# A change to a kernel

A Trainium2 kernel in raw Bass. Each change is traced through the code before it is run; then its result is given, and at the end why.

## The inputs

From the reference program:

~~~python
D_MODEL = 1024
BATCH = 1
SEQ = 2048
DEPTH = 1
PL_DIM = 256
MIX_WIDTH = D_MODEL
DIFF_WIDTH = MIX_WIDTH // 2
RWKV_WIDTH = MIX_WIDTH - DIFF_WIDTH
DIFF_HEAD_DIM = 64
DIFF_HEADS = DIFF_WIDTH // (2 * DIFF_HEAD_DIM)
RWKV_HEAD = 64
RWKV_HEADS = RWKV_WIDTH // RWKV_HEAD
D_DECAY_LORA = 64
D_AAA_LORA = 64
D_GATE_LORA = 160
IN_COLS = 3 * DIFF_WIDTH + 3 * RWKV_WIDTH
ROPE_THETA = 10000.0
Q_BLOCK = 128
NORM_EPS = 1e-6
SUBLN_EPS = 1e-5
GN_EPS = 64e-5
N_GROUPS = 4
EXPERTS_PER_GROUP = 8
N_EXPERTS = N_GROUPS * EXPERTS_PER_GROUP
TOP_K = 2
D_EXPERT = 512
MOE_BLOCK = 128
MAX_POS_OFFSET = 1024
kernel_name = "hymba_diffattn_rwkv7_hmoe_block"
~~~

The reference program's inputs, by name, type and shape:

~~~text
x: float32 [1, 2048, 1024]
p: float32 [1, 1, 2048, 256]
positions: int32 [1, 2048]
attn_norm_g: float32 [1, 1024]
w_in: float32 [1, 1024, 3072]
q_norm_g: float32 [1, 64]
k_norm_g: float32 [1, 64]
lambda_q1: float32 [1, 64]
lambda_k1: float32 [1, 64]
lambda_q2: float32 [1, 64]
lambda_k2: float32 [1, 64]
diff_out_g: float32 [1, 128]
mu_rkv: float32 [1, 3, 512]
mu_wag: float32 [1, 3, 1024]
w0: float32 [1, 512]
w_lora_a: float32 [1, 1024, 64]
w_lora_b: float32 [1, 64, 512]
a0: float32 [1, 512]
a_lora_a: float32 [1, 1024, 64]
a_lora_b: float32 [1, 64, 512]
g_lora_a: float32 [1, 1024, 160]
g_lora_b: float32 [1, 160, 512]
k_k: float32 [1, 512]
k_a: float32 [1, 512]
r_k: float32 [1, 8, 64]
gn_w: float32 [1, 512]
gn_b: float32 [1, 512]
w_out: float32 [1, 1024, 1024]
moe_norm_g: float32 [1, 1024]
w_group: float32 [1, 1024, 4]
w_expert_router: float32 [1, 4, 1024, 8]
w_gate: float32 [1, 32, 1024, 512]
w_up: float32 [1, 32, 1024, 512]
w_down: float32 [1, 32, 512, 1024]
w_pl: float32 [1, 256, 1024]
pl_norm_g: float32 [1, 1024]
pl_gate_norm_g: float32 [1, 1024]
w_pl_gate: float32 [1, 1024, 1024]
~~~

## The kernel

This version passes the check below. Parts that the changes do not touch are left out, as marked.

~~~python
import math
from contextlib import ExitStack, nullcontext
import numpy as np
import concourse.bass as bass
from concourse import mybir
F32 = mybir.dt.float32
I32 = mybir.dt.int32
BF16 = mybir.dt.bfloat16
U32 = mybir.dt.uint32
ALU = mybir.AluOpType
ACT = mybir.ActivationFunctionType
AX = mybir.AxisListType
P = 128
# ... lines 14 to 17 left out
RW = 512
# ... lines 19 to 21 left out
DH = 64
# ... lines 23 to 25 left out
BANK = 512
# ... lines 27 to 34 left out
def phase_project(nc, t, ident):
    with ExitStack() as ctx:
        sb = lambda n, s, d=F32: ctx.enter_context(nc.sbuf_tensor(n, s, d))
        sems = []
        def sem(name):
            sems.append(t["semctx"].enter_context(nc.semaphore(name)))
            return sems[-1]
# ... lines 42 to 48 left out
        bias = sb("lora_bias", [P, 2, RW])
# ... lines 50 to 54 left out
        pw = sb("rsqrt_consts", [P, 4, 16])
# ... lines 56 to 58 left out
        qk = sb("qk_stage", [P, 2, BANK])
        stage = [qk[:, 0, :], qk[:, 1, :]] + [sb(f"z_stage{c}", [P, BANK])[:] for c in range(2, 9)]
# ... lines 61 to 75 left out
        ps = lambda n, s: ctx.enter_context(nc.psum_tensor(n, s, F32))
        pT = ps("p_hT", [P, 2, BANK])
        pZ = ps("p_z", [P, 3, BANK])
        pL = ps("p_l1", [P, BANK])
        pLT = ps("p_l1T", [P, BANK])
# ... lines 81 to 95 left out
        def _(sp):
# ... lines 97 to 110 left out
            sp.dma_start(bias[:, 0, :], t["w0"].partition_broadcast(P)).then_inc(s_par, 16)
            sp.dma_start(bias[:, 1, :], t["a0"].partition_broadcast(P)).then_inc(s_par, 16)
            for c in range(6):
                sp.dma_start(w_sb[:, :, c * BANK:(c + 1) * BANK],
                             t["w_in"][:, c * BANK:(c + 1) * BANK].rearrange("(k p) n -> p k n", p=P)).then_inc(w_in[c], 16)
            def tile(i, j, s, last, load):
# ... lines 117 to 119 left out
                for c in range(2, 9):
                    if c == 2:
                        dst = t["v"][bass.ds(i * P, P), :]
                    elif c < 6:
                        dst = t["zr"][bass.ds(i * P + 1, P), (c - 3) * BANK:(c - 2) * BANK]
                    else:
                        dst = t["lo"][c - 6, bass.ds(i * P, P), :]
                    sp.wait_ge(staged[c], i + 1)
                    sp.dma_start(dst, stage[c]).then_inc(out_dma[c], 16)
                for n, name, rdy, out in ((0, "qT", qkTa, qT_out), (4, "kT", qkTd, kT_out)):
# ... lines 130 to 143 left out
        def _(pool):
            for n, v in enumerate((1.0 / D, 1.0 / DH, NORM_EPS, -0.5)):
                pool.memset(pw[:, n, :], v)
# ... lines 147 to 151 left out
            def rsqrt(out, sums, mean):
                n = out.shape[1]
                pool.tensor_tensor(ms[:, 0:n], sums, pw[:, mean, 0:n], ALU.mult)
                pool.drain()
                pool.tensor_tensor(ms[:, 0:n], ms[:, 0:n], pw[:, 2, 0:n], ALU.add)
                pool.drain()
                return pool.tensor_tensor(out, ms[:, 0:n], pw[:, 3, 0:n], ALU.pow)
# ... lines 159 to 169 left out
        def _(act):
            def square(i, jj, s):
                act.wait_ge(x_in[s], 16 * jj + 16)
                nc.scalar.activation(hn[s][:], x_sb[s][:], ACT.Square, accum_out=ss[:, s:s + 1]).then_inc(ss_done, 1)
            def copy_hT(i, s):
                act.wait_ge(hT_psum, i + 1)
                nc.scalar.copy(hT[s][:, 0:4, 1:P + 1], pT[:, 0, :].rearrange("p (k n) -> p k n", k=4))
# ... lines 177 to 184 left out
            nc.scalar.activation(cos_t[:], turns, ACT.Sin, bias=half_pi[:], scale=-1.0).then_inc(s_trig, 1)
            square(0, 0, 0)
            copy_hT(0, 0)
            def tile(i, j, s, last):
# ... lines 189 to 207 left out
                nc.scalar.activation(qn[:].rearrange("p g d -> p (g d)"), qk[:].rearrange("p a n -> p (a n)"),
                                     ACT.Square).then_inc(sq_done, 1)
# ... lines 210 to 218 left out
                nc.scalar.copy(qkT[:, 0:4, :], pT[:, 0, :].rearrange("p (k n) -> p k n", k=4)).then_inc(qkTa, 1)
            two_by_two(act, TILES, tile)
        @block.vector
        def _(dve):
# ... lines 223 to 231 left out
            nc.vector.tensor_scalar(turns, turns, ROUND, None, ALU.subtract)
# ... lines 233 to 244 left out
            nc.vector.tensor_tensor(wl[:, :, 0, :], wl[:, :, 0, :], wl[:, :, 1, :], ALU.subtract).then_inc(s_wl_rdy, 1)
# ... lines 246 to 255 left out
            def copy_hT(i, s):
                dve.wait_ge(hT_psum, i + 1)
                nc.vector.tensor_copy(hT[s][:, 4:8, 1:P + 1], pT[:, 1, :].rearrange("p (k n) -> p k n", k=4))
# ... lines 259 to 261 left out
            def tile(i, j, s, last):
                if not last:
                    make_hn(i + 1, j + s, 1 - s)
                def evac(c):
# ... lines 266 to 273 left out
                    else:
                        nc.vector.tensor_tensor(stage[c], pZ[:, c % 3, :], bias[:, c - 6, :], ALU.add).then_inc(ev[c], 1)
# ... lines 276 to 282 left out
                nc.vector.tensor_reduce(qss[:], qn[:], AX.X, ALU.add).then_inc(qss_done, 1)
# ... lines 284 to 291 left out
                half = [P, 32, DH // 2]
                c_t = cos_t[:, bass.ds(i, 1), :].broadcast_to(half)
                s_t = sin_t[:, bass.ds(i, 1), :].broadcast_to(half)
# ... lines 295 to 298 left out
                nc.vector.tensor_tensor(qn[:, :, 0:h], by_cos[:, :, 0:h], by_sin[:, :, h:DH], ALU.subtract)
# ... lines 300 to 305 left out
                nc.vector.tensor_copy(qkT[:, 4:8, :], pT[:, 1, :].rearrange("p (k n) -> p k n", k=4)).then_inc(qkTd, 1)
            two_by_two(dve, TILES, tile)
        @block.tensor
        def _(pe):
            def transposes(i, s, first=1):
# ... lines 311 to 313 left out
                for k in range(KD):
                    last = nc.tensor.transpose(pT[:, k // 4, (k % 4) * P:(k % 4 + 1) * P], hn[s][:, k * P:(k + 1) * P], ident[:])
# ... lines 316 to 319 left out
            def tile(i, j, s, last_tile):
# ... lines 321 to 333 left out
                def chunk(c):
                    pe.wait_ge(w_in[c], 16)
                    free_bank(c)
                    for k in range(KD):
                        last = nc.tensor.matmul(pZ[:, c % 3, :], hT[s][:, k, 1:P + 1], w_sb[:, k, c * BANK:(c + 1) * BANK],
# ... lines 339 to 363 left out
                for g in range(8):
                    last = nc.tensor.transpose(pT[:, g // 4, (g % 4) * P:(g % 4 + 1) * P],
# ... lines 366 to 373 left out
        zero = ctx.enter_context(nc.sbuf_tensor("zero_row", [1, QKV], F32))
        block = ctx.enter_context(nc.Block())
        @block.gpsimd
        def _(pool):
            pool.memset(zero[:], 0.0)
            pool.memset(ident[:], 0.0)
            pool.drain()
            pool.affine_select(out=ident[:], in_=ident[:], compare_op=ALU.not_equal, fill=1.0, base=0,
                               pattern=[[-1, P]], channel_multiplier=1).then_inc(s_id, 1)
            pool.drain()
            pool.dma_start(t["zr"][0:1, :], zero[:]).then_inc(s_z, 16)
            pool.wait_ge(s_z, 16)
            pool.wait_ge(s_id, 1)
HEADS = 4
# ... lines 388 to 406 stand in the diff
        ps = lambda n, s: ctx.enter_context(nc.psum_tensor(n, s, F32))
        kT = sb("kT_all", [P, HEADS, TILES, P]); qT = sb("qT_all", [P, HEADS, TILES, P])
# ... lines 409 to 439 stand in the diff
                return t[name][a * P:b * P, h * P:(h + 1) * P].rearrange("(t p) n -> p t n", p=P)
            def load(h, a, b):
                n = part(h, a)
                sp.dma_start(kT[:, h, a:b, :], rows_of("kT", h, a, b)).then_inc(k_in[n], 16)
                sp.dma_start(qT[:, h, a:b, :], rows_of("qT", h, a, b)).then_inc(k_in[n], 16)
                sp.dma_start(v[:, h, a:b, :], rows_of("v", h, a, b)).then_inc(v_in[n], 16)
            load(0, 0, 4)
            for k, name in enumerate(("lambda_q1", "lambda_k1", "lambda_q2", "lambda_k2")):
                sp.dma_start(lp[:, k, :], t[name].partition_broadcast(P)).then_inc(par_in, 16)
            sp.dma_start(og[:], t["diff_out_g"].partition_broadcast(P)).then_inc(par_in, 16)
            for a in range(4, TILES, 4):
                load(0, a, a + 4)
            for h in range(1, HEADS):
                load(h, 0, TILES)
            for g in range(G):
                sp.wait_ge(o_done, g + 1)
                sp.dma_start(t["mix"][ROW[g] * P:(ROW[g] + 1) * P, HEAD[g] * P:(HEAD[g] + 1) * P], o_st[g % 2][:]).then_inc(o_out[g % 2], 16)
            for s in spent:
                sp.sem_clear(s)
            for s in range(2):
                sp.wait_ge(o_out[s], 16 * (G // 2))
        @block.gpsimd
        def _(pool):
            for n, c in enumerate((1.0 / P, SUBLN_EPS, -0.5)):
                pool.memset(pw[:, n:n + 1], c)
            pool.memset(mask[:], 0.0)
            pool.drain()
# ... lines 467 to 495 stand in the diff
                if n >= 2:
                    act.wait_ge(pv_done, n - 1)
# ... lines 498 to 537 stand in the diff
            dve.wait_ge(consts, 1)
            nc.vector.tensor_copy(mask_h[:], mask[:])
# ... lines 540 to 546 stand in the diff
            nc.vector.tensor_tensor(lamn[:], lexp[:, 1:2], lexp[:, 0:1], ALU.subtract)
# ... lines 548 to 642 stand in the diff
                if n >= 1:
                    pe.wait_ge(Tc_done, n)
                for b in range(U[g][u] // P):
                    last = nc.tensor.transpose(pT[:, b * P:(b + 1) * P], prob[g % 2][0][:, u * BANK + b * P:u * BANK + (b + 1) * P], ident[:])
                last.then_inc(T_done, 1)
            def values(g, u):
                n = UNIT0[g] + u
                if u == 0:
                    pe.wait_ge(v_in[part(HEAD[g], ROW[g])], 16)
                    if g >= 1:
                        pe.wait_ge(on_done, g)
                pe.wait_ge(Tc_done, n + 1)
                for b in range(U[g][u] // P):
                    kb = 4 * u + b
# ... lines 657 to 676 stand in the diff
GN_EPS = 64e-5
LEVELS = (1, 2, 4, 8, 16, 32)
class Events:
    def __init__(self, sem, names):
        self.sem, self.at = sem, {n: k + 1 for k, n in enumerate(names)}
        assert len(self.at) == len(names)
        self.n, self.seen = len(names), 0
    def value(self, name, step):
        return self.nth(self.at[name], step)
    def nth(self, k, step):
        return step * self.n + (self.n + k)
    def in_order(self, name):
        assert self.at[name] == self.seen % self.n + 1, (name, self.seen % self.n)
# ... lines 690 to 705 left out
CHUNKS = (slice(0, CK), slice(CK, 2 * CK))
def phase_rwkv(nc, t, ident):
    with ExitStack() as ctx:
        sb = lambda n, s, d=F32: ctx.enter_context(nc.sbuf_tensor(n, s, d))
        sem = lambda n: t["semctx"].enter_context(nc.semaphore(n))
# ... lines 711 to 725 left out
        TT = two("c_TT", [P, HV, CK]); X = sb("c_X", [P, HV, CK])
        WU = sb("c_WU", [P, HV, 2, DH]); RpT = sb("c_RpT", [P, 4, P]); Y0 = sb("c_Y0", [P, RW])
        MT = sb("c_MT", [P, 2, 4, DH]); NN = sb("c_NN", [P, 2, 4, DH]); St = sb("c_Stmp", [P, 4, DH])
        S = [two(f"c_S{k}", [P, 4, DH]) for k in range(2)]
# ... lines 730 to 733 left out
        ps = ctx.enter_context(nc.psum_tensor("p_ring", [P, 8, BANK], F32))
        z_in = [sem(f"C_z_in{k}") for k in range(2)]; g_in = [sem(f"C_g_in{k}") for k in range(2)]; par = sem("C_params"); o_out = sem("C_out")
# ... lines 736 to 739 left out
        def bank(name):
            return ps[:, MAIN_JOBS.index(name) % BANKS, :] if name in MAIN_JOBS else ps[:, BANKS + PREP_JOBS.index(name) % 2, :]
# ... lines 742 to 744 left out
        def steps(eng, body):
            body(-1, 1, {"prep"}, None)
            body(0, 0, {"main", "prep"}, None)
            with eng.Fori(0, (TILES - 2) // 2) as j:
                body(j * 2 + 1, 1, {"main", "tail", "prep"}, j)
                body(j * 2 + 2, 0, {"main", "tail", "prep"}, j)
            body(TILES - 1, 1, {"main", "tail"}, None)
            body(TILES, 0, {"tail"}, None)
        def nth(tile, j, ahead):
            return tile // 2 if isinstance(tile, int) else j + ahead
        def group(name):
            return "tail" if name in TAIL else "prep" if name in PREP else "main"
# ... lines 757 to 759 left out
        def _(sp):
# ... lines 761 to 764 left out
            def load(i, s):
                sp.dma_start(z[s][:], t["zr"][bass.ds(i * P + 1, P), :]).then_inc(z_in[s], 16)
                sp.dma_start(rkv[s][:], t["zr"][bass.ds(i * P, P), :]).then_inc(z_in[s], 16)
                sp.dma_start(sig[s][:], t["lo"][0, bass.ds(i * P, P), :]).then_inc(z_in[s], 16)
                sp.dma_start(a[s][:], t["lo"][1, bass.ds(i * P, P), :]).then_inc(z_in[s], 16)
            load(0, 0)
            load(1, 1)
            sp.sem_inc(o_out, 16)
            sp.dma_start(g[0][:], t["lo"][2, 0:P, :]).then_inc(g_in[0], 16)
            sp.dma_start(g[1][:], t["lo"][2, P:2 * P, :]).then_inc(g_in[1], 16)
            def step(i, s, what, j):
                if "tail" in what:
                    sp.wait_ge(PO.sem, PO.value("out", i))
                    sp.dma_start(t["mix"][bass.ds((i - 1) * P, P), RW:2 * RW], yo[:]).then_inc(o_out, 16)
                    if "prep" in what:
                        sp.dma_start(g[1 - s][:], t["lo"][2, bass.ds((i + 1) * P, P), :]).then_inc(g_in[1 - s], 16)
# ... lines 781 to 787 left out
            with sp.Fori(0, (TILES - 2) // 2 - 1) as j:
                step(j * 2 + 1, 1, {"main", "tail", "prep"}, j)
                reload(j * 2 + 2, 0)
                step(j * 2 + 2, 0, {"main", "tail", "prep"}, j)
                reload(j * 2 + 3, 1)
            step(TILES - 3, 1, {"main", "tail", "prep"}, None)
            step(TILES - 2, 0, {"main", "tail", "prep"}, None)
            step(TILES - 1, 1, {"main", "tail"}, None)
            step(TILES, 0, {"tail"}, None)
            sp.wait_ge(o_out, 16 * (TILES + 1))
        @block.gpsimd
        def _(pool):
# ... lines 800 to 809 left out
            for c in range(2):
                r = slice(c * CK, c * CK + CK)
# ... lines 812 to 825 left out
            def step(i, s, what, j):
                n = 1 - s
                def ev(name, make):
                    if group(name) in what:
# ... lines 830 to 836 left out
                real = "prep" in what
                if real:
                    pool.wait_ge(z_in[n], nth(i + 1, j, 1) * 64 + 64)
                    pool.tensor_tensor(rkv[n][:], rkv[n][:], z[n][:], ALU.subtract)
# ... lines 841 to 848 left out
                ev("rsk", mul(rsk[:], ssk[:], cst[:, 2, :], ALU.pow))
                if real:
                    pool.wait_ge(AC.sem, AC.value("cumsb", i))
                ev("ex", mul(cumsb[:], cumsb[:], sig[n][:], ALU.subtract))
# ... lines 853 to 857 left out
                    pool.wait_ge(AC.sem, AC.value("P", i))
# ... lines 859 to 869 left out
                if "tail" in what:
# ... lines 871 to 875 left out
                ev("rsy", mul(rsy[:], tiny[:], cst[:, 2, :], ALU.pow))
                if "tail" in what:
                    pool.wait_ge(DV.sem, DV.value("yn", i))
                    pool.wait_ge(g_in[n], nth(i - 1, j, 0) * 16 + 16)
                    pool.wait_ge(o_out, i * 16)
# ... lines 881 to 892 left out
        def _(act):
            act.wait_ge(cs_p, 1)
            def step(i, s, what, j):
                n = 1 - s
                def ev(name, make, *waits):
                    if group(name) in what:
# ... lines 899 to 912 left out
                def tr(level, f):
                    evac(f"Tr{level}{f}", TT[s][:, half(f), :], narrow)
                def w_(f):
                    evac(f"W{f}", WU[:, half(f), :, :].rearrange("p h a d -> p h (a d)"), four)
                def x_(level, f):
                    evac(f"X{level}{f}", X[:, half(f), :], narrow)
                if "prep" in what:
# ... lines 920 to 922 left out
                    nc.scalar.activation(Pt[:], bank("cum"), ACT.Exp, scale=-DECAY)
                ev("P", lambda: nc.scalar.activation(iP[:], bank("cum"), ACT.Exp, scale=DECAY))
# ... lines 925 to 931 left out
                ev("sqk", lambda: nc.scalar.activation(sq[:], kk0[:], ACT.Square), (PO, "kk0"))
                tr(1, "a")
                tr(1, "b")
                ev("Pex", lambda: nc.scalar.activation(Pex[:], cumsb[:], ACT.Exp, scale=-DECAY), (PO, "ex"))
# ... lines 936 to 945 left out
                ev("sqy", lambda: nc.scalar.activation(sq[:], y[:], ACT.Square), (DV, "yc"))
                ev("pc", lambda: nc.scalar.activation(pc[n][:], bank("pc")[:, 0:8].rearrange("p (a c) -> p a c", c=2), ACT.Exp, scale=-DECAY),
# ... lines 948 to 964 left out
        def _(dve):
# ... lines 966 to 979 left out
            def step(i, s, what, j):
                n = 1 - s
                started = not (isinstance(i, int) and i < 0)
                def ev(name, make, *waits):
                    if group(name) in what:
# ... lines 985 to 993 left out
                def fill_T(name, level, f):
                    def make():
                        src = bank(name)[:, 0:4 * CK].rearrange("p (h n) -> p h n", h=4)
                        m = lv[:, level, :].unsqueeze(1).broadcast_to([P, 4, CK])
                        return nc.vector.copy_predicated(T[s][:, half(f), :], m, src)
                    ev(name, make, (PE, name))
                def masked(name, dst, f):
                    ev(name, lambda: nc.vector.tensor_tensor(dst[s][:, half(f), :, :].rearrange("p h k n -> p h (k n)"),
# ... lines 1002 to 1004 left out
                if "main" in what:
# ... lines 1006 to 1014 left out
                if "prep" in what:
# ... lines 1016 to 1020 left out
                if "prep" in what:
                    dve.wait_ge(AC.sem, AC.value("sqk", i))
                    nc.vector.tensor_reduce(ssk[:], heads(sq[:]), AX.X, ALU.add)
# ... lines 1024 to 1050 left out
                if "tail" in what:
# ... lines 1052 to 1074 left out
        def _(pe):
            pe.wait_ge(cs_p, 1)
            def step(i, s, what, j):
# ... lines 1078 to 1128 left out
                def cols(b, h, w):
# ... lines 1130 to 1208 left out
def half(f):
# ... lines 1210 to 1246 left out
class Rsqrt:
# ... lines 1248 to 1254 left out
    def __call__(self, out, total, i, done):
# ... lines 1256 to 1262 left out
        pool.tensor_tensor(out, self.ms[:], self.c[:, 2:3], ALU.pow).then_inc(done, 1)
def phase_out(nc, t, ident, logits):
    with ExitStack() as ctx:
        sb = lambda n, s, d=F32: ctx.enter_context(nc.sbuf_tensor(n, s, d))
        sem = lambda n: t["semctx"].enter_context(nc.semaphore(n))
# ... lines 1268 to 1273 left out
        ps = lambda n, s: ctx.enter_context(nc.psum_tensor(n, s, F32))
# ... lines 1275 to 1283 left out
        def _(sp):
# ... lines 1285 to 1289 left out
            for h in range(2):
                sp.dma_start(w_sb[:, :, h * BANK:(h + 1) * BANK],
                             t["w_out"][:, h * BANK:(h + 1) * BANK].rearrange("(k p) n -> p k n", p=P)).then_inc(s_w[h], 16)
# ... lines 1293 to 1301 left out
            def step(i, s):
                more = known(i) is None or i < TILES - 2
# ... lines 1304 to 1330 left out
        def _(act):
# ... lines 1332 to 1338 left out
            for h in range(2):
                half = slice(h * BANK, (h + 1) * BANK)
                act.wait_ge(s_w[h], 16)
                split_high(nc, w2[0][:, :, half], w_sb[:, :, half]).then_inc(w_high, 1)
            def step(i, s):
# ... lines 1344 to 1351 left out
                nc.scalar.activation(h2[s][:], x1[s][:], ACT.Square, accum_out=ss[:, s:s + 1]).then_inc(ss_done, 1)
# ... lines 1353 to 1355 left out
        def _(dve):
# ... lines 1357 to 1367 left out
            for h in range(2):
                half = slice(h * BANK, (h + 1) * BANK)
                dve.wait_ge(w_high, h + 1)
                split_low(nc, w2[1][:, :, half], w_sb[:, :, half], w2[0][:, :, half]).then_inc(w_low, 1)
            def step(i, s):
# ... lines 1373 to 1379 left out
                for h in range(2):
                    dve.wait_ge(out_done, i * 2 + (h + 1))
                    half = slice(h * BANK, (h + 1) * BANK)
                    nc.vector.tensor_tensor(x1[s][:, half], p_o[:, h, :], x[s][:, half], ALU.add).then_inc(x1_half[h], 1)
# ... lines 1384 to 1395 left out
        def _(pe):
# ... lines 1397 to 1417 left out
            def step(i, s):
                pe.wait_ge(mT_a, i + 1)
                pe.wait_ge(mT_d, i + 1)
                for h in range(2):
# ... lines 1422 to 1424 left out
                    matmul_split(nc, p_o[:, h, :], lambda part, k: mixT[s][part][:, k, :],
                                 lambda part, k: w2[part][:, k, h * BANK:(h + 1) * BANK], KD).then_inc(out_done, 1)
# ... lines 1427 to 1435 left out
def phase_route(nc, t, logits, wts, dest, ids, tab, ends, order, weights, w_in, scratch):
    with ExitStack() as ctx:
        sb = lambda n, s, d=F32: ctx.enter_context(nc.sbuf_tensor(n, s, d))
        sem = lambda n: t["semctx"].enter_context(nc.semaphore(n))
# ... lines 1440 to 1447 left out
        before = sb("r_before", [P, P]); ones = sb("r_ones", [P, P])
# ... lines 1449 to 1483 left out
        def _(act):
            act.wait_ge(s_gm, 1)
            nc.scalar.activation(gex[:], gex[:], ACT.Exp).then_inc(s_ge, 1)
            act.wait_ge(s_d, 1)
            nc.scalar.activation(diff[:], diff[:], ACT.Exp).then_inc(s_de, 1)
        @block.tensor
        def _(pe):
# ... lines 1491 to 1494 left out
            nc.tensor.matmul(ps_r[:], before[:], flat, start=True, stop=True).then_inc(s_rk, 1)
# ... lines 1496 to 1501 left out
        def _(dve):
# ... lines 1503 to 1517 left out
            tt(gex[:], logits[:, :, 0:GROUPS], gmax[:, :, 0:1].broadcast_to(s4), ALU.subtract).then_inc(s_gm, 1)
# ... lines 1519 to 1538 left out
            tt(diff[:].unsqueeze(2), emax[:, :, 1:2], emax[:, :, 0:1], ALU.subtract).then_inc(s_d, 1)
# ... lines 1540 to 1659 left out
def phase_experts(nc, t, ident, ids, tab, ends, order, weights, s_w, w_plg):
    with ExitStack() as ctx:
        sb = lambda n, s, d=F32: ctx.enter_context(nc.sbuf_tensor(n, s, d))
        sem = lambda n: t["semctx"].enter_context(nc.semaphore(n))
# ... lines 1664 to 1667 left out
        ps = lambda n, s: ctx.enter_context(nc.psum_tensor(n, s, F32))
# ... lines 1669 to 1677 left out
        def _(sp):
            def load(turn, s, before):
                e = sp.value_load(order[0:1, bass.ds(turn, 1)], min_val=0, max_val=EXPERTS - 1)
                if known(turn) is None or turn >= SLOTS:
                    blocks = sp.value_load(ends[0:1, bass.ds(turn - SLOTS, 1)], min_val=1, max_val=BLOCKS)
                    sp.wait_ge(s_w[s], before * (3 * 16) + 16)
# ... lines 1684 to 1734 left out
        def _(act):
# ... lines 1736 to 1750 left out
            def copy_y(i, s):
                act.wait_ge(y_psum, i + 1)
                store_free(act, i, s)
                nc.scalar.copy(y[s][:, 0:BANK], p_y[:, 0, :]).then_inc(y_half[0], 1)
            steps(act, step)
        @block.vector
        def _(dve):
# ... lines 1758 to 1763 left out
            def copy_y(i, s):
# ... lines 1765 to 1767 left out
                nc.vector.tensor_copy(y[s][:, BANK:D], p_y[:, 1, :]).then_inc(y_half[1], 1)
# ... lines 1769 to 1783 left out
        def _(pe):
# ... lines 1785 to 1815 left out
            def down(i):
                slot = slot_of(i)
                pe.wait_ge(hT_sb, i + 1)
                for half in range(2):
                    pe.wait_ge(y_half[half], i)
# ... lines 1821 to 1835 left out
def phase_final(nc, t, ident, wq, wts, dest):
    with ExitStack() as ctx:
        sb = lambda n, s, d=F32: ctx.enter_context(nc.sbuf_tensor(n, s, d))
        sem = lambda n: t["semctx"].enter_context(nc.semaphore(n))
# ... lines 1840 to 1847 left out
        ps = lambda n, s: ctx.enter_context(nc.psum_tensor(n, s, F32))
# ... lines 1849 to 1917 left out
        def _(act):
            def square(i, s):
                act.wait_ge(ss_done, i)
                act.wait_ge(x2_done, i + 1)
                nc.scalar.activation(junk[:], x2[s][:], ACT.Square, accum_out=ss[:, s:s + 1]).then_inc(ss_done, 1)
# ... lines 1923 to 1925 left out
            def copy_pT(i, s):
                act.wait_ge(pT_psum, i + 1)
                split_high(nc, pT[s][0][:].rearrange("p k n -> p (k n)"), p_pT[:, 0:PL]).then_inc(pT_a, 1)
            def square_pl(i, s):
                act.wait_ge(pl_psum, i + 1)
                act.wait_ge(pss_done, i)
                nc.scalar.activation(junk2[:].rearrange("p (a n) -> p a n", a=2), p_pl[:], ACT.Square,
                                     accum_out=pss[:, s:s + 1]).then_inc(pss_done, 1)
# ... lines 1934 to 1937 left out
            for h in range(2):
                half = slice(h * BANK, (h + 1) * BANK)
                split_high(nc, wq2[0][:, :, half], wq[:, :, half]).then_inc(w_high, 1)
# ... lines 1941 to 1956 left out
        def _(dve):
            def combine(i, s):
                dve.wait_ge(y_in[s], 16 * (i + 2 - s))
                dve.wait_ge(x1_in[s], 8 * (i + 2 - s))
                if known(i) is None or i >= 2:
                    dve.wait_ge(out_done, i - 1)
                nc.vector.scalar_tensor_tensor(x2[s][:], y[s][0][:], wts[:, bass.ds(i, 1), 0], x1[s][:], ALU.mult, ALU.add)
                dve.drain()
                nc.vector.scalar_tensor_tensor(x2[s][:], y[s][1][:], wts[:, bass.ds(i, 1), 1], x2[s][:], ALU.mult, ALU.add).then_inc(x2_done, 1)
# ... lines 1966 to 1994 left out
            for h in range(2):
                half = slice(h * BANK, (h + 1) * BANK)
                dve.wait_ge(w_high, h + 2)
                split_low(nc, wq2[1][:, :, half], wq[:, :, half], wq2[0][:, :, half]).then_inc(w_low, 1)
# ... lines 1999 to 2057 left out
        sb = lambda n, s, d=F32: ctx.enter_context(nc.sbuf_tensor(n, s, d))
# ... lines 2059 to 2104 left out
~~~

## The check

Each version is built for the chip and then run in the instruction-level simulator with its race detector on. The run must end, and the outputs must be finite and agree with the reference within bounds. A version can fail by a data race, a semaphore race, a deadlock, NaN or inf, wrong values, a read of memory that it has not written, or a refusal by the build. The simulator fills memory that was never written with NaN and refuses most reads of bytes that still belong to an earlier tile.

## Change 1, to the kernel above

~~~diff
--- before.py
+++ after.py
@@ -388,19 +388,30 @@
 SUBLN_EPS = 1e-5
 LAM_INIT = 0.8 - 0.6 * math.exp(0.0)
 MASKED = -1e30
-WIDE = 2 * BANK
+WIDE = BANK + BANK // 2
 def phase_attention(nc, t, ident, spent=()):
     G = HEADS * TILES
     HEAD = [g // TILES for g in range(G)]
     ROW = [g % TILES if HEAD[g] % 2 == 0 else TILES - 1 - g % TILES for g in range(G)]
     KEYS = [(i + 1) * P for i in ROW]
     CH = [-(-w // WIDE) for w in KEYS]
-    W = [[min(WIDE, KEYS[g] - c * WIDE) for c in range(CH[g])] for g in range(G)]
+    EDGE = [[(c * (KEYS[g] // P) // CH[g]) * P for c in range(CH[g] + 1)] for g in range(G)]
+    W = [[EDGE[g][c + 1] - EDGE[g][c] for c in range(CH[g])] for g in range(G)]
+    PAIRS = [(g, c) for g in range(G) for c in range(CH[g])]
     PAIR0 = [sum(CH[:g]) for g in range(G + 1)]
+    N = len(PAIRS)
     UN = [-(-w // BANK) for w in KEYS]
     U = [[min(BANK, KEYS[g] - u * BANK) for u in range(UN[g])] for g in range(G)]
     UNIT0 = [sum(UN[:g]) for g in range(G + 1)]
-    TWO = [sum(n == 2 for n in CH[:g]) for g in range(G + 1)]
+    MULTI = [sum(n > 1 for n in CH[:g]) for g in range(G + 1)]
+    def combined_beside(n):
+        if n == N:
+            return [(G - 1, u) for u in range(UN[G - 1])]
+        g, c = PAIRS[n]
+        if g == 0:
+            return []
+        a, b = -(-c * UN[g - 1] // CH[g]), -(-(c + 1) * UN[g - 1] // CH[g])
+        return [(g - 1, u) for u in range(a, b)]
     with ExitStack() as ctx:
         sb = lambda n, s, d=F32: ctx.enter_context(nc.sbuf_tensor(n, s, d))
         sem = lambda n: t["semctx"].enter_context(nc.semaphore(n))
@@ -409,31 +420,33 @@
         v = sb("v_all", [P, HEADS, TILES, P])
         prob = [[sb(f"prob{s}{m}", [P, TILES * P]) for m in range(2)] for s in range(2)]
         aT = [sb(f"attnT{s}", [P, BANK]) for s in range(2)]
-        o_st = [sb(f"o_stage{s}", [P, P]) for s in range(2)]
-        o_n = [sb(f"o_over_den{s}", [P, P]) for s in range(2)]; sq_junk = sb("o_sq", [P, P])
+        o_n = [sb(f"o_over_den{s}", [P, P]) for s in range(4)]; o_st = [sb(f"o_stage{s}", [P, P]) for s in range(2)]
+        sq_junk = sb("o_sq", [P, 2, P])
         mask = sb("causal_mask", [P, P]); mask_h = sb("causal_mask_half", [P, P], BF16); ident_h = sb("ident_half", [P, P], BF16)
-        nmax = [sb(f"neg_max{s}", [P, 2, 2]) for s in range(2)]
-        sums = [sb(f"prob_sums{s}", [P, 2, 2]) for s in range(2)]
-        diff = sb("max_diff", [P, 2]); fac = sb("chunk_factor", [P, 2])
-        den = sb("denominator", [P, 2]); rden = [sb(f"inv_denominator{s}", [P, 2]) for s in range(2)]
-        kap = sb("map_ratio", [P, 2])
-        oss = sb("o_sumsq", [P, 2]); ors = sb("o_rstd", [P, 2]); oms = sb("o_ms", [P, 1])
+        nmax = [sb(f"neg_max{s}", [P, 3, 2]) for s in range(2)]
+        sums = [sb(f"prob_sums{s}", [P, 3, 2]) for s in range(2)]
+        fac = [sb(f"chunk_factor{s}", [P, 2, 2]) for s in range(2)]; part_sum = sb("scaled_sums", [P, 2, 2])
+        den = sb("denominator", [P, 2]); rden = [sb(f"inv_denominator{s}", [P, 2]) for s in range(4)]
+        kap = sb("map_ratio", [P, 3])
+        oss = sb("o_sumsq", [P, 4]); ors = sb("o_rstd", [P, 1]); oms = sb("o_ms", [P, 1])
         pw = sb("o_consts", [P, 3])
         lamn = sb("neg_lam", [P, 1])
         lp = sb("lam_params", [P, 4, DH]); lprod = sb("lam_prod", [P, 2, DH]); lsum = sb("lam_sum", [P, 2]); lexp = sb("lam_exp", [P, 2])
         og = sb("o_gain", [P, P])
-        pS = ps("p_scores", [P, 3, WIDE]); pT = ps("p_attnT", [P, BANK]); pO = ps("p_o", [P, P])
+        pS = [ps(f"p_scores{s}", [P, 3 * BANK]) for s in range(2)]; pT = ps("p_attnT", [P, BANK]); pO = ps("p_o", [P, P])
         k_in = [sem(f"B_k{n}") for n in range(HEADS + 3)]; v_in = [sem(f"B_v{n}") for n in range(HEADS + 3)]; par_in = sem("B_par")
-        consts = sem("B_consts"); half = sem("B_half"); lam_s = sem("B_lam_sum"); lam_e = sem("B_lam_exp")
-        s_done = sem("B_scores"); max_done = sem("B_max"); run_done = sem("B_running_max"); exp_done = sem("B_exp")
-        d_done = sem("B_max_diff"); f_done = sem("B_factor"); kap_done = sem("B_ratio")
+        consts = sem("B_consts"); half = sem("B_half"); gained = sem("B_gain"); lam_s = sem("B_lam_sum"); lam_e = sem("B_lam_exp")
+        s_done = sem("B_scores"); tail_done = sem("B_scores_tail"); max_done = sem("B_max"); exp_done = sem("B_exp")
+        fac_done = sem("B_factor"); resc_done = sem("B_rescaled")
         attn_done = sem("B_attn"); T_done = sem("B_attnT_psum"); Tc_done = sem("B_attnT")
-        pv_done = sem("B_pv"); on_done = sem("B_o_over_den")
-        oss_done = sem("B_oss"); ors_done = sem("B_ors"); o_done = sem("B_o")
+        pv_done = sem("B_pv"); on_done = sem("B_o_over_den"); oss_done = sem("B_oss"); o_done = sem("B_o")
         o_out = [sem(f"B_out{s}") for s in range(2)]
         block = ctx.enter_context(nc.Block())
         def part(h, row):
             return row // 4 if h == 0 else h + 3
+        def scores_of(n, w):
+            step = BANK if w <= BANK else WIDE
+            return pS[n % 2][:, 0:2 * step].rearrange("p (m k) -> p m k", m=2)[:, :, 0:w]
         @block.sync
         def _(sp):
             def rows_of(name, h, a, b):
@@ -467,29 +480,38 @@
             pool.affine_select(out=mask[:], in_=mask[:], compare_op=ALU.is_ge, fill=MASKED, base=0,
                                pattern=[[-1, P]], channel_multiplier=1).then_inc(consts, 1)
             pool.drain()
+            pool.wait_ge(gained, 1)
             for g in range(G):
-                s = g % 2
+                o = o_n[g % 4]
                 pool.wait_ge(oss_done, g + 1)
-                pool.tensor_tensor(oms[:], oss[:, s:s + 1], pw[:, 0:1], ALU.mult)
+                pool.tensor_scalar(oms[:], oss[:, g % 4:g % 4 + 1], pw[:, 0:1], pw[:, 1:2], ALU.mult, ALU.add)
                 pool.drain()
-                pool.tensor_tensor(oms[:], oms[:], pw[:, 1:2], ALU.add)
+                pool.tensor_tensor(ors[:], oms[:], pw[:, 2:3], ALU.pow)
+                if g >= 2:
+                    pool.wait_ge(o_out[g % 2], (g // 2) * 16)
+                pool.tensor_tensor(o_st[g % 2][:], o[:], og[:], ALU.mult)
                 pool.drain()
-                pool.tensor_tensor(ors[:, s:s + 1], oms[:], pw[:, 2:3], ALU.pow).then_inc(ors_done, 1)
-                pool.drain()
+                pool.tensor_scalar(o_st[g % 2][:], o_st[g % 2][:], ors[:], None, ALU.mult).then_inc(o_done, 1)
         @block.scalar
         def _(act):
             act.wait_ge(lam_s, 1)
             nc.scalar.activation(lexp[:], lsum[:], ACT.Exp).then_inc(lam_e, 1)
-            def exp(g, c, m):
-                k = 2 * (PAIR0[g] + c) + m
-                act.wait_ge(max_done, k + 1)
-                if c == 1:
-                    act.wait_ge(run_done, 2 * TWO[g] + m + 1)
-                nc.scalar.activation(prob[g % 2][m][:, c * WIDE:c * WIDE + W[g][c]], pS[:, k % 3, 0:W[g][c]], ACT.Exp,
+            def exp(n, m):
+                g, c = PAIRS[n]
+                act.wait_ge(max_done, n + 1)
+                nc.scalar.activation(prob[g % 2][m][:, EDGE[g][c]:EDGE[g][c + 1]], scores_of(n, W[g][c])[:, m, :], ACT.Exp,
                                      bias=nmax[g % 2][:, c, m:m + 1], accum_out=sums[g % 2][:, c, m:m + 1]).then_inc(exp_done, 1)
-            def factor(g):
-                act.wait_ge(d_done, TWO[g] + 1)
-                nc.scalar.activation(fac[:], diff[:], ACT.Exp).then_inc(f_done, 1)
+            def rescale(g):
+                c = CH[g] - 1
+                for m in range(2):
+                    nc.scalar.activation(fac[g % 2][:, 0:c, m], nmax[g % 2][:, 0:c, m], ACT.Exp,
+                                         bias=nmax[g % 2][:, c, m:m + 1], scale=-1.0).then_inc(fac_done, 1)
+                act.wait_ge(exp_done, 2 * PAIR0[g + 1])
+                act.wait_ge(fac_done, 2 * MULTI[g] + 2)
+                for j in range(c):
+                    p0 = prob[g % 2][0][:, EDGE[g][j]:EDGE[g][j + 1]]
+                    last = nc.scalar.activation(p0, p0, ACT.Copy, scale=fac[g % 2][:, j, 0:1])
+                last.then_inc(resc_done, 1)
             def copy_aT(g, u):
                 n = UNIT0[g] + u
                 act.wait_ge(T_done, n + 1)
@@ -498,40 +520,25 @@
                 nc.scalar.copy(aT[n % 2][:, 0:U[g][u]], pT[:, 0:U[g][u]]).then_inc(Tc_done, 1)
             def take_o(g):
                 act.wait_ge(pv_done, UNIT0[g + 1])
-                if g >= 2:
-                    act.wait_ge(o_done, g - 1)
-                nc.scalar.activation(o_n[g % 2][:], pO[:], ACT.Copy, scale=rden[g % 2][:, 0:1]).then_inc(on_done, 1)
-            def square_o(g):
-                act.wait_ge(on_done, g + 1)
-                act.wait_ge(oss_done, g)
-                nc.scalar.activation(sq_junk[:], o_n[g % 2][:], ACT.Square, accum_out=oss[:, g % 2:g % 2 + 1]).then_inc(oss_done, 1)
-            exp(0, 0, 0)
-            exp(0, 0, 1)
-            for g in range(G):
-                more = g + 1 < G
-                if CH[g] == 2:
-                    factor(g)
-                if g >= 1:
-                    take_o(g - 1)
-                copy_aT(g, 0)
-                if more:
-                    exp(g + 1, 0, 0)
-                if g >= 1:
-                    square_o(g - 1)
-                if UN[g] > 1:
-                    copy_aT(g, 1)
-                if more:
-                    exp(g + 1, 0, 1)
-                if UN[g] > 2:
-                    copy_aT(g, 2)
-                if more and CH[g + 1] == 2:
-                    exp(g + 1, 1, 0)
-                if UN[g] > 3:
-                    copy_aT(g, 3)
-                if more and CH[g + 1] == 2:
-                    exp(g + 1, 1, 1)
+                if g >= 4:
+                    act.wait_ge(o_done, g - 3)
+                nc.scalar.activation(o_n[g % 4][:], pO[:], ACT.Copy, scale=rden[g % 4][:, 0:1]).then_inc(on_done, 1)
+            def turned(n):
+                for h, u in combined_beside(n):
+                    copy_aT(h, u)
+                    if u == 0 and h >= 1:
+                        take_o(h - 1)
+            for n in range(N):
+                if n >= 1:
+                    turned(n - 1)
+                exp(n, 0)
+                exp(n, 1)
+                g, c = PAIRS[n]
+                if c >= 1 and c == CH[g] - 1:
+                    rescale(g)
+            turned(N - 1)
+            turned(N)
             take_o(G - 1)
-            square_o(G - 1)
         @block.vector
         def _(dve):
             dve.wait_ge(par_in, 16 * 5)
@@ -540,7 +547,7 @@
             nc.vector.tensor_copy(ident_h[:], ident[:]).then_inc(half, 1)
             nc.vector.tensor_tensor(lprod[:, 0, :], lp[:, 0, :], lp[:, 1, :], ALU.mult)
             nc.vector.tensor_tensor(lprod[:, 1, :], lp[:, 2, :], lp[:, 3, :], ALU.mult)
-            nc.vector.tensor_scalar(og[:], og[:], 1.0 - LAM_INIT, None, ALU.mult)
+            nc.vector.tensor_scalar(og[:], og[:], 1.0 - LAM_INIT, None, ALU.mult).then_inc(gained, 1)
             dve.drain()
             nc.vector.tensor_reduce(lsum[:], lprod[:], AX.X, ALU.add).then_inc(lam_s, 1)
             dve.wait_ge(lam_e, 1)
@@ -548,95 +555,97 @@
             dve.drain()
             nc.vector.tensor_scalar(lamn[:], lamn[:], -LAM_INIT, None, ALU.add)
             dve.drain()
-            def pair_max(g, c, m):
-                k = 2 * (PAIR0[g] + c) + m
-                dve.wait_ge(s_done, k + 1)
-                nc.vector.tensor_reduce(nmax[g % 2][:, c, m:m + 1], pS[:, k % 3, 0:W[g][c]], AX.X, ALU.max, negate=True).then_inc(max_done, 1)
-                if c == 1:
+            def maxima(n):
+                g, c = PAIRS[n]
+                now = nmax[g % 2][:, c, :]
+                dve.wait_ge(s_done, n + 1)
+                if c == 0:
+                    nc.vector.tensor_reduce(now, scores_of(n, W[g][c]), AX.X, ALU.max, negate=True).then_inc(max_done, 1)
+                else:
+                    nc.vector.tensor_reduce(now, scores_of(n, W[g][c]), AX.X, ALU.max, negate=True)
                     dve.drain()
-                    nc.vector.tensor_tensor(nmax[g % 2][:, 1, m:m + 1], nmax[g % 2][:, 1, m:m + 1], nmax[g % 2][:, 0, m:m + 1], ALU.min).then_inc(run_done, 1)
+                    nc.vector.tensor_tensor(now, now, nmax[g % 2][:, c - 1, :], ALU.min).then_inc(max_done, 1)
             def ratios(g):
-                s = g % 2
-                if CH[g] == 2:
+                c, r = CH[g] - 1, rden[g % 4]
+                dve.wait_ge(exp_done, 2 * PAIR0[g + 1])
+                d = sums[g % 2][:, c, :]
+                if c:
+                    dve.wait_ge(fac_done, 2 * MULTI[g] + 2)
+                    nc.vector.tensor_tensor(part_sum[:, 0:c, :], fac[g % 2][:, 0:c, :], sums[g % 2][:, 0:c, :], ALU.mult)
+                    for j in range(c):
+                        dve.drain()
+                        nc.vector.tensor_tensor(den[:], d, part_sum[:, j, :], ALU.add)
+                        d = den[:]
                     dve.drain()
-                    nc.vector.tensor_tensor(diff[:], nmax[s][:, 1, :], nmax[s][:, 0, :], ALU.subtract).then_inc(d_done, 1)
-                    dve.wait_ge(f_done, TWO[g] + 1)
-                    dve.wait_ge(exp_done, 2 * PAIR0[g + 1])
-                    nc.vector.tensor_tensor(den[:], fac[:], sums[s][:, 0, :], ALU.mult)
+                nc.vector.reciprocal(r[:], d)
+                dve.drain()
+                nc.vector.scalar_tensor_tensor(kap[:, c:c + 1], d[:, 0:1], r[:, 1:2], lamn[:], ALU.mult, ALU.mult)
+                dve.drain()
+                if c:
+                    nc.vector.tensor_scalar(kap[:, 0:c], fac[g % 2][:, 0:c, 1], kap[:, c:c + 1], None, ALU.mult)
                     dve.drain()
-                    nc.vector.tensor_tensor(den[:], den[:], sums[s][:, 1, :], ALU.add)
-                    dve.drain()
-                else:
-                    dve.wait_ge(exp_done, 2 * PAIR0[g + 1])
-                    nc.vector.tensor_copy(den[:], sums[s][:, 0, :])
-                    dve.drain()
-                nc.vector.reciprocal(rden[s][:], den[:])
+                    dve.wait_ge(resc_done, MULTI[g] + 1)
+            def combine(g, u):
+                a, b = u * BANK, u * BANK + U[g][u]
+                for j in range(CH[g]):
+                    lo, hi = max(a, EDGE[g][j]), min(b, EDGE[g][j + 1])
+                    if lo < hi:
+                        p0, p1 = prob[g % 2][0][:, lo:hi], prob[g % 2][1][:, lo:hi]
+                        last = nc.vector.scalar_tensor_tensor(p0, p1, kap[:, j:j + 1], p0, ALU.mult, ALU.add)
+                last.then_inc(attn_done, 1)
+            def square_sum(g):
+                o = o_n[g % 4][:]
+                dve.wait_ge(on_done, g + 1)
+                nc.vector.tensor_tensor_reduce(sq_junk[:, g % 2, :], o, o, 1.0, 0.0, ALU.mult, ALU.add, oss[:, g % 4:g % 4 + 1]).then_inc(oss_done, 1)
+            for n in range(N + 1):
+                if n < N:
+                    maxima(n)
+                for g, u in combined_beside(n):
+                    if u == 0:
+                        ratios(g)
+                    combine(g, u)
+                if n >= 1:
+                    for g, u in combined_beside(n - 1):
+                        if u == 0 and g >= 1:
+                            square_sum(g - 1)
+            for g in (G - 2, G - 1):
                 dve.drain()
-                nc.vector.scalar_tensor_tensor(kap[:, 0:1], den[:, 0:1], rden[s][:, 1:2], lamn[:], ALU.mult, ALU.mult)
-                dve.drain()
-                if CH[g] == 2:
-                    nc.vector.tensor_tensor(kap[:, 1:2], kap[:, 0:1], fac[:, 1:2], ALU.mult)
-                    dve.drain()
-            def combine(g, u):
-                cols = slice(u * BANK, u * BANK + U[g][u])
-                p0, p1 = prob[g % 2][0][:, cols], prob[g % 2][1][:, cols]
-                if CH[g] == 2 and u < 2:
-                    nc.vector.tensor_scalar(p1, p1, kap[:, 1:2], None, ALU.mult)
-                    dve.drain()
-                    nc.vector.scalar_tensor_tensor(p0, p0, fac[:, 0:1], p1, ALU.mult, ALU.add).then_inc(attn_done, 1)
-                else:
-                    nc.vector.scalar_tensor_tensor(p0, p1, kap[:, 0:1], p0, ALU.mult, ALU.add).then_inc(attn_done, 1)
-            def output(g):
-                dve.wait_ge(ors_done, g + 1)
-                if g >= 2:
-                    dve.wait_ge(o_out[g % 2], (g // 2) * 16)
-                nc.vector.scalar_tensor_tensor(o_st[g % 2][:], o_n[g % 2][:], ors[:, g % 2:g % 2 + 1], og[:],
-                                               ALU.mult, ALU.mult).then_inc(o_done, 1)
-            pair_max(0, 0, 0)
-            pair_max(0, 0, 1)
-            for g in range(G):
-                more = g + 1 < G
-                ratios(g)
-                combine(g, 0)
-                if more:
-                    pair_max(g + 1, 0, 0)
-                if UN[g] > 1:
-                    combine(g, 1)
-                if more:
-                    pair_max(g + 1, 0, 1)
-                if UN[g] > 2:
-                    combine(g, 2)
-                if more and CH[g + 1] == 2:
-                    pair_max(g + 1, 1, 0)
-                if UN[g] > 3:
-                    combine(g, 3)
-                if more and CH[g + 1] == 2:
-                    pair_max(g + 1, 1, 1)
-                if g >= 1:
-                    output(g - 1)
-            output(G - 1)
+                square_sum(g)
         @block.tensor
         def _(pe):
             pe.wait_ge(half, 1)
-            def scores(g, c):
-                n, h = PAIR0[g] + c, HEAD[g]
+            def scores(n):
+                g, c = PAIRS[n]
+                h, w, out = HEAD[g], W[g][c], scores_of(n, W[g][c])
+                diag = c == CH[g] - 1
                 pe.wait_ge(k_in[part(h, ROW[g])], 32)
-                if n >= 1:
-                    pe.wait_ge(exp_done, 2 * n - 1)
-                diag = c == CH[g] - 1
-                last = [None, None]
-                for a in range(0, W[g][c], BANK):
-                    b = min(a + BANK, W[g][c])
-                    k0 = (c * WIDE + a) // P
+                if n >= 2:
+                    pe.wait_ge(exp_done, 2 * n - 2)
+                def product(m, a, b, stop):
+                    r = slice(DH * m, DH * m + DH)
+                    k0 = (EDGE[g][c] + a) // P
+                    return nc.tensor.matmul(out[:, m, a:b], qT[r, h, ROW[g], :], kT[r, h, k0:k0 + (b - a) // P, :], start=True, stop=stop)
+                def add(m, what):
+                    return nc.tensor.matmul(out[:, m, w - P:w], ident_h[:], what[:], start=False, stop=True)
+                if w <= BANK:
                     for m in range(2):
-                        r = slice(DH * m, DH * m + DH)
-                        last[m] = nc.tensor.matmul(pS[:, (2 * n + m) % 3, a:b], qT[r, h, ROW[g], :], kT[r, h, k0:k0 + (b - a) // P, :],
-                                                   start=True, stop=not (diag and b == W[g][c]))
-                if diag:
-                    for m in range(2):
-                        last[m] = nc.tensor.matmul(pS[:, (2 * n + m) % 3, W[g][c] - P:W[g][c]], ident_h[:], mask_h[:], start=False, stop=True)
-                for m in range(2):
-                    last[m].then_inc(s_done, 1)
+                        last = product(m, 0, w, not diag)
+                    if diag:
+                        for m in range(2):
+                            last = add(m, mask_h)
+                else:
+                    mid = WIDE - BANK
+                    tail = product(0, BANK, w, not diag)
+                    if diag:
+                        tail = add(0, mask_h)
+                    tail.then_inc(tail_done, 1)
+                    product(1, mid, w, not diag)
+                    product(0, 0, BANK, True)
+                    pe.wait_ge(tail_done, sum(W[x][y] > BANK for x, y in PAIRS[:n]) + 1)
+                    last = product(1, 0, mid, True)
+                    if diag:
+                        last = add(1, mask_h)
+                last.then_inc(s_done, 1)
             def turn(g, u):
                 n = UNIT0[g] + u
                 pe.wait_ge(attn_done, n + 1)
@@ -657,20 +666,17 @@
                     last = nc.tensor.matmul(pO[:], aT[n % 2][:, b * P:(b + 1) * P], v[:, HEAD[g], kb, :],
                                             start=(kb == 0), stop=(kb == ROW[g]))
                 last.then_inc(pv_done, 1)
-            scores(0, 0)
-            for g in range(G):
-                more = g + 1 < G
-                if more:
-                    scores(g + 1, 0)
-                if g >= 1:
-                    values(g - 1, UN[g - 1] - 1)
-                for u in range(UN[g]):
-                    turn(g, u)
-                    if u == min(1, UN[g] - 1) and more and CH[g + 1] == 2:
-                        scores(g + 1, 1)
-                    if u > 0:
-                        values(g, u - 1)
-            values(G - 1, UN[G - 1] - 1)
+            scores(0)
+            before = None
+            for n in range(N + 1):
+                if n + 1 < N:
+                    scores(n + 1)
+                for unit in combined_beside(n):
+                    turn(*unit)
+                    if before:
+                        values(*before)
+                    before = unit
+            values(*before)
 HV = 8
 CK = 64
 DECAY = math.exp(-0.5)
~~~

### Trace

1. The hunks, in order.
   - Constants: `WIDE` becomes 768. `EDGE`, `PAIRS`, `N`, `MULTI` and `combined_beside` are new; `W` now comes from `EDGE`.
   - Allocations: `o_n`, `rden` and `oss` go to four slots. `nmax` and `sums` are [P,3,2]; `fac` is two slots of [P,2,2]. `pS` becomes two [P,1536] PSUM tensors. `gained`, `tail_done`, `fac_done` and `resc_done` are added; `run_done`, `d_done`, `f_done`, `kap_done` and `ors_done` go.
   - Pool: norm in `tensor_scalar` form, now also writing `o_st`.
   - ACT: `rescale`, `turned` and a new loop; `square_o` is removed.
   - DVE: `gained`, `maxima`, `ratios`, `combine`, `square_sum` and a new loop; `output` is removed.
   - PE: `scores` with a split bank, and a new loop.

2. Shapes. For 16 rows CH=3 and EDGE is 0, 640, 1280, 2048. For 13 rows it is 0, 512, 1024, 1664. For 7 rows CH=2 gives 0, 384, 896. For 12 rows the widths are 768 and 768. No width exceeds 768, and at most three chunks occur, so `nmax` (3) and `fac` (2) are large enough.

3. PSUM space. Two tensors of 3*512 fp32 take six banks; `pT` and `pO` take two. The total is eight, as before. SBUF grows by about 1 KiB for `o_n`, 0.5 KiB for `sq_junk` and some small tiles, so no sum is needed.

4. Does the split bank spoil accumulation? For w=768, map 0 covers columns 0..767 (bank 0 and half of bank 1). Map 1 covers 768..1535 (the other half of bank 1, and bank 2).
   - `tail = product(0, BANK, w, not diag)` starts in bank 1, and the mask add to it follows at w-128 >= 512, still in bank 1.
   - `product(1, mid, w, not diag)` starts bank 2, and `product(0, 0, BANK, True)` starts bank 0.
   - `product(1, 0, mid, True)` then clears bank 1's bits, but the tail group is finished and, per the Trainium skill's PSUM page, only bits are cleared, never data.
   - `add(1, mask_h)` lands at 768+w-128 >= 1280, in bank 2, whose bits that map's earlier product set.
   For w <= 512 each map has its own bank. The arithmetic holds.

5. Row tiles: map 0 uses partitions 0..63 and map 1 uses 64..127, and both write bank 1. The Trainium skill's PSUM page says different row tiles must not write one bank at the same time. `pe.wait_ge(tail_done, sum(...) + 1)` stands between them, and each wide pair increments exactly once, by its last tail instruction. The mask adds use all 128 rows, so they are not a disjoint row tile of the same mode, and matmuls complete in order. Closed.

6. Are the scores overwritten early? `scores(n)` waits `exp_done >= 2*n - 2`, which means both exponentials of pairs 0..n-2. `pS[n % 2]` was last used by n-2. ACT reads pair n after `max_done >= n + 1`, which follows the DVE reduction. DVE and ACT therefore never read one bank together, and a multi-bank read is legal. Closed.

7. Slots of `nmax`, `sums` and `fac` between g and g-2.
   - `ratios(g-2)` runs on DVE at pair PAIR0[g-1], before `maxima` of g, and it waits for `fac_done`, so the ACT reads of `nmax` have ended. The biases in the exponentials of g-2 are covered by the `exp_done` wait behind `s_done`.
   - ACT's first exponential of g waits `max_done` of g, which lies after `ratios(g-2)`; that covers `sums` and `fac`.

8. `rescale`: `fac` = exp(-nmax_j + nmax_c) = exp(max_j - max_c), the right factor. It is written with two increments, and ACT waits `2 * MULTI[g] + 2` before using it as a scale. It also waits `2 * PAIR0[g + 1]` before touching `prob`. DVE waits `resc_done >= MULTI[g] + 1` before `combine`. Only the last copy increments; ACT is a strict FIFO, so the earlier copies are ahead of it.

9. `ratios`: for c=2, `part_sum` is products, then two drained adds into `den`. `kap[c]` = den0 * rden1 * lamn, and `kap[0:c]` multiplies by map 1's factors. With `prob[0]` rescaled and `take_o` scaling by rden0, the result is the reference's difference. For c=0, `d` is `sums` directly. Each dependent pair has a `dve.drain()`. `combine` on unit 1 of a 16-row tile cuts 512..640 with kap[0] and 640..1024 with kap[1], which agrees with `EDGE`.

10. Does `combined_beside` cover every unit? For UN=1, CH=3 the ranges are 0..1, 1..1, 1..1. For UN=4, CH=3 they are 0..2, 2..3, 3..4. Unit 0 is always at c=0, and the last bound is UN. The final tile (head 3, row 0) is served by n == N.

11. Deadlock, middle trip n.
   - PE `scores(n+1)` needs exponentials through n-1.
   - ACT reaches exp(n-1) after `turned(n-2)`, whose transposes PE issues in trip n-2 once DVE's combines of n-2 are done.
   - DVE's `ratios` at n needs exp and rescale through n-1, which need only DVE's `maxima(n-1)`.
   - Within a trip, `turn(h,1)` waits for `Tc_done` from `turned(n)`, after exp(n), which needs only `maxima(n)`, already past.
   - `take_o(h-1)` follows `copy_aT(h,0)`; PE issues `turn(h,0)` and then `values` of the last unit of h-1, so `pv_done` reaches UNIT0[h]. `values(h,0)` then gets `on_done >= h`.
   - First trip: `combined_beside(0)` is empty and `scores(1)` waits for nothing from exp.
   - Last: `turned(N-1)`, `turned(N)`, `take_o(G-1)` match PE's final `values(*before)`.
   No cycle appears.

12. `prob[g % 2]` reuse: the first exponential of g+2 follows `turned(n-1)`, whose `copy_aT` waits for `T_done` of the last unit of g. DVE's reads precede `attn_done`. Closed.

13. Output chain. `square_sum(g-1)` runs one pair after `combine(g,0)`, and the tail loop does G-2 and G-1. Since the last tile has one pair, `square_sum(G-3)` falls at n == N, so none is missed. `take_o(g)` waits `o_done >= g - 3`, so `o_n`, and `oss` through `on_done`, are free of tile g-4's Pool reads. `rden[g % 4]` is rewritten after `square_sum(g-4)` saw `on_done`.

14. Pool: `gained` orders the scaled `og`. `oms`, `ors` and `o_st` have drains between producer and reader. `o_st` is reused only after `o_out[g % 2] >= (g // 2) * 16`. All operands are in SBUF.

15. Legality of new forms: Pool `tensor_scalar` takes two fp32 [P,1] scalars, and `tensor_tensor_reduce` passes two ops, scale, seed and an fp32 accumulator. The Trainium skill does not give these builders' argument lists; nothing printed contradicts them.

16. Weighing: the riskiest access is map 1's write into bank 1 beside map 0's tail, closed by `pe.wait_ge(tail_done, ...)`. The residual risk is in the builder's forms of step 15. The forecast is that the version passes.

Verdict before the run: it passes the check (chance of passing: 84 in 100).

### Result

The version passed the check. It also gave the right result on a Trainium2 chip.

## Why change 1 passed

A near version failed with a data race:

~~~text
RaceCondition: Single-core race (core 0)
WRITE(o_sq) without proper synchronization with prior op WRITE(o_sq) which is DVE instruction #1090, but this WRITE is only synchronized with DVE instructions through #1089.
Prior Instruction I-5287 : DVE TENSOR_TENSOR_REDUCE wait:S[B_o_over_den]>=62 out=[dt.float32@o_sq_set+128:[[256, 128], [1, 128]], dt.float32@o_sumsq_set+1:[[4, 128], [1, 1]]] in=[dt.float32@o_over_den1_set:[[128, 128], [1, 128]], dt.float32@o_over_den1_set:[[128, 128], [1, 128]], 0, 1] isa_opcode=174 verify=True op_name=TENSOR_TENSOR_REDUCE rd1_en=True subdim=0 shape=CustomDveShape.TTSS imm2=0.0 row=1 perf_max=0 stateful=False 
[cut]
~~~

From that version to this one:

~~~diff
--- before.py
+++ after.py
@@ -609,6 +609,7 @@
                         if u == 0 and g >= 1:
                             square_sum(g - 1)
-            square_sum(G - 2)
-            square_sum(G - 1)
+            for g in (G - 2, G - 1):
+                dve.drain()
+                square_sum(g)
         @block.tensor
         def _(pe):
~~~

The easiest break is the scratch write at the end of the vector queue. `square_sum(g)` writes `sq_junk[:, g % 2, :]`, so tiles two apart share a slot.

Inside the main loop, each `ratios` call runs `dve.drain()`, so one lies between any two `square_sum` calls two tiles apart. After the loop no `ratios` follows. At n == N the loop runs `square_sum(61)` (G is 64), and the last two calls do 62 and 63. Tiles 61 and 63 both write slot 1.

In the near version those last calls had no drain. Its message names the prior write: `wait:S[B_o_over_den]>=62` is tile 61, with output `o_sq_set+128`, slot 1. The refused write is only synchronized through #1089, one short of #1090; it is likely tile 63's, the next write of slot 1, though the text that would name it is cut. The `for g in (G - 2, G - 1):` loop with `dve.drain()` before each `square_sum(g)` closes that gap.

The rule comes from the message: on DVE, a second write of the same bytes needs synchronization with the first. The printed code gives `sq_junk` no reader, so harm from that clash on a chip is doubtful, and no chip run of the near version is shown.

The trace in hindsight. The forecast was right, but the deciding place was missed. Step 13 recounts the tail correctly ("`square_sum(G-3)` falls at n == N", tile 61), yet it checks only `o_n`, `oss` and `rden`. No step asks who orders two writes of `sq_junk[:, g % 2, :]`, and the tail's `dve.drain()` is never cited. Step 16 puts the riskiest access in bank 1; the near run shows another that the race detector refuses.

Step 15 rested on a guess about argument forms; the build accepting them settles it. The pass also agrees with the account of the split bank in steps 4 and 5, and the chip run gave the right result.

To carry over. When work moves into a software pipeline, check each two-slot scratch tile again in the calls after the loop: the drains that separated its same-engine writes inside the loop may have no counterpart there.
